# A change to a kernel

A Trainium2 kernel in raw Bass. Each change is traced through the code before it is run; then its result is given, and at the end why.

## The inputs

From the reference program:

~~~python
D_MODEL = 1024
BATCH = 1
SEQ = 512
DEPTH = 1
N_MEM = 256
XATTN_HEADS = 4
XATTN_HEAD_DIM = D_MODEL // XATTN_HEADS
D_FF = 2816
GLA_HEADS = 4
GLA_DK = 64
GLA_DV = 128
GLA_KEY_W = GLA_HEADS * GLA_DK
GLA_VAL_W = GLA_HEADS * GLA_DV
GATE_RANK = 16
GATE_TAU = 16.0
CHUNK = 64
CONV_W = 512
CONV_K = 3
D_MIX = GLA_VAL_W + CONV_W
EPS = 1e-6
IN_SPLITS = (GLA_KEY_W, GLA_KEY_W, GLA_VAL_W, GLA_VAL_W, GATE_RANK, GATE_RANK,
             CONV_W, CONV_W, CONV_W)
D_IN = sum(IN_SPLITS)
DEPTH_2 = 2
N_MIXERS = 2
N_META = 16
N_HEADS = 16
QK_NOPE_DIM = 64
QK_ROPE_DIM = 32
QK_HEAD_DIM = QK_NOPE_DIM + QK_ROPE_DIM
V_HEAD_DIM = 64
Q_LORA_RANK = 384
KV_LORA_RANK = 256
ROPE_THETA = 10000.0
Q_BLOCK = 128
POOL_WINDOWS = (2, 4, 8, 16)
N_POOL_GROUPS = len(POOL_WINDOWS)
POOL_GROUP_DIM = D_MODEL // N_POOL_GROUPS
CONV_WIDTH = 3
NORM_EPS = 1e-6
N_MLA_LAYERS = len(range(0, DEPTH_2, N_MIXERS))
N_POOL_LAYERS = DEPTH_2 - N_MLA_LAYERS
_drawn_inputs = setup_inputs
def setup_inputs(seed=0):
    out = dict(first_inputs(seed))
    for name, value in second_inputs(seed + 1).items():
        if name != "x":
            out[name + "_2"] = value
    return out
def setup_inputs(seed=0):
    import zlib
    import numpy as np
    out = dict(_drawn_inputs(seed))
    spreads = {}
    factors = {'ffn1_norm': 3.031,
     'gla_norm': 5.481,
     'conv_b': 3.444,
     'xattn_norm': 8.0,
     'mem_norm': 7.861,
     'ffn2_norm': 5.431,
     'ffn_conv_b_2': 5.291}
    for name, (base, spread) in spreads.items():
        noise = np.random.default_rng([zlib.crc32(name.encode()), seed]).standard_normal(out[name].shape)
        drawn = base * np.exp(spread * noise) if base else spread * noise
        out[name] = __import__('jax').numpy.asarray(drawn.astype(out[name].dtype))
    for name, factor in factors.items():
        out[name] = (out[name] * factor).astype(out[name].dtype)
    return out
~~~

## The kernel

This version passes the check below. Parts that the changes do not touch are left out, as marked.

~~~python
from contextlib import ExitStack
import numpy as np
import concourse.bass as bass
from concourse import mybir
F32 = mybir.dt.float32
F32R = mybir.dt.float32r
U32 = mybir.dt.uint32
ALU = mybir.AluOpType
ACT = mybir.ActivationFunctionType
AX = mybir.AxisListType
P = 128
D = 1024
KD = D // P
S1 = 512
# ... lines 15 to 17 left out
NEAR = META - 4
# ... lines 19 to 28 left out
MEM = 256
XH_HEADS, XHD = 4, 256
# ... lines 31 to 36 left out
RAW, SPLIT = 4, 2
# ... lines 38 to 91 left out
    def inc(self, ins, key):
        self.done += 1
        assert self.order[key] == self.done, (key, self.done)
        ins.then_inc(self.sem, 1)
    def wait(self, eng, key):
        eng.wait_ge(self.sem, self.order[key])
# ... lines 98 to 121 left out
def program(nc, ctx, A, out):
    def sb(name, shape, dt=F32, scope=ctx):
        return scope.enter_context(nc.sbuf_tensor(name, shape, dt))
# ... lines 125 to 159 left out
    x_in = sb("x_in", [P, S1 // P, D], scope=start)
    meta_in = sb("meta_in", [META, D], scope=start)
# ... lines 162 to 211 left out
    mix_o.close()
    xat = ExitStack()
    mem_in = sb("mem_in", [P, 2, D], scope=xat)
    m_hi = sb("m_hi", [P, KD, MEM], F32R, xat)
    m_lo = sb("m_lo", [P, KD, MEM], F32R, xat)
    m_acc = sb("m_acc", [P, MEM], scope=xat)
    m_sq = sb("m_sq", [P, 2, MEM], scope=xat)
    m_ms = sb("m_ms", [P, MEM + 2], scope=xat)
    m_sd = sb("m_sd", [P, MEM + 2], scope=xat)
    m_rn = sb("m_rn", [P, MEM + 2], scope=xat)
# ... lines 222 to 232 stand in the diff
    o_lo = sb("o_lo", [P, KD, S1], F32R, xat_o)
    sb("xat_o_room", [P, 4160], scope=xat_o)
    xo_hi = sb("xo_hi", [P, SLOT], F32R, xat_o)
    xo_lo = sb("xo_lo", [P, SLOT], F32R, xat_o)
    xat_o.close()
    mla = ExitStack()
    v4 = sb("v4", [P, 2, 5, 4 * VD], scope=mla)
    r_kv = sb("r_kv", [P, KPAD], scope=mla)
    ct = sb("ct", [P, S2], scope=mla)
    mst = sb("mst", [P, 16, 5, 3], scope=mla)
# ... lines 243 to 278 left out
    out_tok = sb("out_tok", [P, S1 // P, D], scope=end)
    f_sq = sb("f_sq", [P, 2, D], scope=end)
    f_gain = sb("f_gain", [P, 2, D], scope=end)
# ... lines 282 to 285 left out
    M_tok = flat(M)[:, 0:NT * D].rearrange("p (t d) -> p t d", t=NT)
    e_hi, e_lo = ([flat(t)[:, i * SLOT:(i + 1) * SLOT] for i in range(2)] for t in (XHI, XLO))
    gain_row = flat(sq)[:, 0:D]
    QA, QB = slice(0, QW[0]), slice(QW[0], S2)
    LIVE, LA = slice(NEAR, S2), slice(NEAR, QW[0])
# ... lines 291 to 301 left out
    unit_summed = sem("unit_summed")
    unit_read = sem("unit_read")
# ... lines 304 to 343 left out
    act_x = Signal(sem("act_x"))
    dve_x = Signal(sem("dve_x"))
# ... lines 346 to 376 left out
    def ffn_units(wg, wu, wd, u_tile0, by_row=False, straight_end=False, seven=False):
        segs = []
        gv, uv = by_tile(wg, 0, KD), by_tile(wu, 0, KD)
        for f0, n in SEVEN_PARTS if seven else PARTS:
# ... lines 381 to 393 left out
            if by_row:
                row = wd.rearrange("(f k p) m -> f p k m", p=P, k=1)
                if f0 + n < FT:
                    segs.append(Loop(2, [Unit(1, D, lambda i, k=f0 + j: row[k + 4 * i]) for j in range(4)]))
                else:
                    segs += [Unit(1, D, lambda i, k=f0 + j: row[k]) for j in range(n)]
# ... lines 400 to 420 left out
    for hf in range(2):
        xat_units += [straight(w_kv[2 * P * i:2 * P * (i + 1), D + 512 * hf:D + 512 * (hf + 1)]
# ... lines 423 to 445 left out
    phase("xat", xat_units)
# ... lines 447 to 466 left out
    XAT_HELD = PHASE["xat"] + 3 * KD + 2
# ... lines 468 to 480 left out
        at = PHASE[name] + 2 * SEVEN_PARTS[0][1] + KD
# ... lines 482 to 522 left out
    def hi_lo_pieces(n, it, u, part):
        r, s_hi, dst = n % RAW, slot(n, it)[0], slot(n, it)[part]
        if u.form == "kv":
            v = raw[:, r, 0:u.kt * u.cols].rearrange("p (g t m) -> p g t m", t=2, m=NOPE)
            half = u.kt * u.cols // 2
            cut = [slice(t * half, (t + 1) * half) for t in range(2)]
            return [(dst[:, c].rearrange("p (g m) -> p g m", m=NOPE), v[:, :, t, :],
                     s_hi[:, c].rearrange("p (g m) -> p g m", m=NOPE)) for t, c in enumerate(cut)]
        if u.form is None:
            w = u.kt * u.cols
            cut = (slice(0, w // 2), slice(w // 2, w))
# ... lines 534 to 577 left out
    def seven_place(z, v, i):
# ... lines 579 to 581 left out
        s, c = (z.n + (r - 4) // 2) % SPLIT, slice(r % 2 * 512, (r % 2 + 1) * 512)
# ... lines 583 to 598 left out
    HALF_A, HALF_B = slice(0, 256), slice(256, 512)
# ... lines 600 to 614 left out
    def dve_low(dve, n, i, steps=1):
        dve.wait_ge(hi_done, halves(n, 0, 0, i + 1))
        d, r, h = hi_lo_pieces(n, 0, FLAT[n], 1)[i]
        nc.vector.tensor_tensor(d, r, h.bitcast(F32), ALU.subtract).then_inc(lo_done, steps)
    def pool_unit(pool, n, it, u):
        if n in seven_of:
            z = seven_of[n]
            v, second = divmod(n - z.n, 2)
            for i in ((3, 6) if second else (0,)):
                s_hi, s_lo = seven_place(z, v, i)
                seven_hi_wait(pool, z, v, i)
                ins = nc.gpsimd.tensor_tensor(s_lo, seven_source(z, v, i), s_hi.bitcast(F32), ALU.subtract)
# ... lines 627 to 634 left out
        for i, (d, r, h) in enumerate(pieces):
            if u.form is None or i == 0:
                pool.wait_ge(hi_done, halves(n, it, 0, i + 1 if u.form is None else 2))
            ins = nc.gpsimd.tensor_tensor(d, r, h.bitcast(F32), ALU.subtract)
# ... lines 639 to 642 left out
    def act_hi(act, n, it, u):
# ... lines 644 to 650 left out
        for d, r, _ in hi_lo_pieces(n, it, u, 0):
            ins = nc.scalar.activation(d, r, ACT.Copy)
# ... lines 653 to 670 left out
    def hidden_cols(blk):
        at = LAST_AT if blk == 3 else 0
        return slice(at, at + width(blk))
# ... lines 674 to 683 left out
    def pe_unit(pe, n, it, u, ahi, alo, outs, ready=None, cols0=0, signal=True, wait=True, ks=None, lows=True):
# ... lines 685 to 689 left out
        for k in ks or range(u.kt):
# ... lines 691 to 698 left out
            for ps, c, w in outs:
                nc.tensor.matmul(ps, wh, ahi(k)[:, c:c + w], start=(k == 0), stop=False)
            for ps, c, w in outs:
                nc.tensor.matmul(ps, wh, alo(k)[:, c:c + w], start=False, stop=False)
            for ps, c, w in outs:
                ins = nc.tensor.matmul(ps, wl, ahi(k)[:, c:c + w], start=False, stop=(k == u.kt - 1))
# ... lines 705 to 709 left out
    def pe_norm(pe, s, pair, blk):
        pe.wait_ge(acc_done, KD * s + KD)
        for ps, c, w in outs_of(pair, blk):
            ins = nc.tensor.matmul(ps, ones, acc[:, c:c + w], start=True, stop=True)
        return ins
    def pe_square(pe, s, pair, blk, k):
        pe.wait_ge(sq_done, KD * s + k + 1)
        for ps, c, w in outs_of(pair, blk):
            ins = nc.tensor.matmul(ps, ones, sq[:, k % 2, c:c + w], start=(k == 0), stop=(k == KD - 1))
# ... lines 719 to 756 left out
    def act_split(act, d, m, j, blk, gain):
        nc.scalar.activation(hi_in(d, m, blk), xt(m, blk), ACT.Identity, scale=gain(m)).then_inc(x_hi, 1)
# ... lines 759 to 762 left out
    def dve_split(dve, d, m, blk, gain):
        dve.wait_ge(x_hi, m + (KD * d + 1))
        nc.vector.scalar_tensor_tensor(lo_in(d, m, blk), xt(m, blk), gain(m), hi_in(d, m, blk).bitcast(F32), ALU.mult,
                                       ALU.subtract).then_inc(x_lo, 1)
# ... lines 767 to 783 left out
    def act_rsqrt(act, dst, v):
        act_link(act, nc.scalar.activation(dst, v, ACT.Ln))
        return nc.scalar.activation(dst, dst, ACT.Exp, scale=-0.5)
# ... lines 787 to 790 left out
    def dve_norm(dve, link, s, pair, blk, rc=0):
# ... lines 792 to 796 left out
        if rc:
            link(nc.vector.tensor_scalar(ms[:, w:w + rc], PS[pair][:, 1, 0:rc], 1.0 / D, EPS, ALU.mult, ALU.add))
        total = PS[3][:, 1, :] if s == S_FFN1 else psv(pair, blk)
        nc.vector.tensor_scalar(sv(ms[:, 0:w], blk), total, 1.0 / D, EPS, ALU.mult, ALU.add).then_inc(norm_ms, 1)
# ... lines 801 to 825 left out
    def act_start(act):
# ... lines 827 to 832 left out
        x_ready_act.inc(nc.scalar.activation(x_tile(1), x_bank(1), ACT.Copy), ("x", 1))
# ... lines 834 to 924 left out
    def pe_row_product(m, k, t, c, start, stop):
        s_hi, s_lo = slot(m, 0)
        ps, cs = PS[tile_pair(t)][:, c, :], slice(c * 512, (c + 1) * 512)
# ... lines 928 to 1078 left out
        ins = nc.scalar.activation(seven_place(z, v, i)[0], seven_source(z, v, i), ACT.Copy)
# ... lines 1080 to 1086 left out
    def act_seven(act, z):
        g0 = z.inv * FT + z.f0
        def snap(v, which, i):
# ... lines 1090 to 1093 left out
            nc.scalar.activation(SNAP[which], c if which == 1 else a, ACT.Copy).then_inc(st_snap, 1)
# ... lines 1095 to 1112 left out
        def split(v, a):
            act.wait_ge(hid_prod, g0 + v + a)
            nc.scalar.activation(h_hi[:, v - 1 + a, 0:S1], hidden_bank(z, a), ACT.Copy).then_inc(hid_hi, 1)
        for v in range(z.nt):
            for i in range(7):
# ... lines 1118 to 1135 left out
                elif i == 1:
                    seven_prod_wait(act, z, v, 0)
                    act.wait_ge(raw_loaded[z.end % RAW], 16 * (z.end // RAW + 1))
                    for d, r, _ in hi_lo_pieces(z.end, 0, FLAT[z.end], 0):
                        nc.scalar.activation(d, r, ACT.Copy).then_inc(hi_done, 1)
# ... lines 1141 to 1146 left out
    def act_forms(act, z, k):
        act.wait_ge(xf_ready, 4 * z.inv + k + 1)
        nc.scalar.activation(z.t_hi[:, :, k, :], forms_at(k), ACT.Copy).then_inc(xf_hi, 1)
    def act_normed(act, z, k):
        act.wait_ge(unit_summed, z.n - KD)
        nc.scalar.activation(z.b_hi[:, k:k + 5:4, 0:S1], M[:, k:k + 5:4, 0:S1], ACT.Copy).then_inc(xf_hi, 1)
# ... lines 1153 to 1155 left out
    def act_ffn(act, name, blk, inv, s, after):
# ... lines 1157 to 1159 left out
        for pi, (f0, nt) in enumerate(SEVEN_PARTS if blk == 1 else PARTS):
# ... lines 1161 to 1179 left out
            def up(it, n=n, pi=pi, f0=f0, count=count):
                for a in range(2):
# ... lines 1182 to 1217 left out
                    nc.scalar.activation(h_hi[:, a + 2 * it, hidden_cols(blk)], hid[:, 0:w], ACT.Copy).then_inc(hid_hi, 1)
# ... lines 1219 to 1272 left out
    def dve_seven_low(dve, z, v, i):
        s_hi, s_lo = seven_place(z, v, i)
        seven_hi_wait(dve, z, v, i)
        nc.vector.tensor_tensor(s_lo, seven_source(z, v, i), s_hi.bitcast(F32), ALU.subtract).then_inc(st_lo_dve, 1)
# ... lines 1277 to 1281 left out
    def dve_seven(dve, z):
# ... lines 1283 to 1292 left out
        def second_b(v):
            out_wait(v, 4, 2)
            nc.vector.scalar_tensor_tensor((UP_TILES if v % 2 else GATE_TILES)[1][:, HALF_B], seven_banks(z, v)[0], -1.0, SNAP[1],
                                           ALU.mult, ALU.subtract).then_inc(st_out, 1)
# ... lines 1297 to 1309 left out
        def low(v, a):
            dve.wait_ge(hid_hi, g0 + v + a)
            nc.vector.tensor_tensor(h_lo[:, v - 1 + a, 0:S1], hidden_bank(z, a), h_hi[:, v - 1 + a, 0:S1].bitcast(F32),
                                    ALU.subtract).then_inc(hid_lo, 1)
# ... lines 1314 to 1340 left out
    def dve_forms(dve, link, z, k, gain):
# ... lines 1342 to 1349 left out
        nc.vector.scalar_tensor_tensor(t[:, 3, :], t[:, 1, :], -1.0, b21, ALU.mult, ALU.subtract).then_inc(xf_ready, 1)
    def dve_forms_low(dve, z, k):
        dve.wait_ge(xf_hi, 8 * z.inv + k + 1)
        nc.vector.tensor_tensor(z.t_lo[:, :, k, :], forms_at(k), z.t_hi[:, :, k, :].bitcast(F32), ALU.subtract).then_inc(xf_lo, 1)
    def dve_normed_low(dve, z, k):
        dve.wait_ge(xf_hi, 8 * z.inv + 4 + k + 1)
        nc.vector.tensor_tensor(z.b_lo[:, k:k + 5:4, 0:S1], M[:, k:k + 5:4, 0:S1], z.b_hi[:, k:k + 5:4, 0:S1].bitcast(F32),
                                ALU.subtract).then_inc(xf_lo, 1)
# ... lines 1358 to 1370 left out
    def dve_ffn(dve, link, name, blk, inv, s, after):
# ... lines 1372 to 1381 left out
        for pi, (f0, nt) in enumerate(SEVEN_PARTS if blk == 1 else PARTS):
# ... lines 1383 to 1398 left out
            def up(it, n=n, f0=f0, pi=pi, nt=nt):
                for a in range(2):
# ... lines 1401 to 1418 left out
                    nc.vector.tensor_tensor(h_lo[:, a + 2 * it, hidden_cols(blk)], hid[:, 0:w],
                                            h_hi[:, a + 2 * it, hidden_cols(blk)].bitcast(F32), ALU.subtract).then_inc(hid_lo, 1)
# ... lines 1421 to 1438 left out
            def down(it, n=n, pi=pi, n_down=n_down):
                next_seven = seven_of.get(n + KD)
                for j in range(4):
# ... lines 1442 to 1449 left out
                    ps = psv((n + j) % 4, blk)
                    if pi:
                        dve.wait_ge(unit_read, later(n_down, it, j + 1))
                    if blk == 1:
                        nc.vector.scalar_tensor_tensor(xt(m, 1), ps, 0.5, xt(m, 1), ALU.mult, ALU.add).then_inc(unit_read, 1)
                    elif pi == 0:
                        nc.vector.tensor_copy(sv(M[:, m, 0:w], blk), ps).then_inc(unit_read, 1)
                    else:
                        nc.vector.tensor_tensor(sv(M[:, m, 0:w], blk), ps, sv(M[:, m, 0:w], blk), ALU.add).then_inc(unit_read, 1)
# ... lines 1459 to 1474 left out
    def act_out(act):
        def square(t, c):
            dve_end.wait(act, ("f", t, c))
            cs = slice(c * 512, (c + 1) * 512)
# ... lines 1479 to 1483 left out
        def x_rows(t, pair):
            turned.wait(act, ("x_out", t))
            act_end.inc(nc.scalar.activation(by_half(out_tok[:, t, :]), PS[pair][:, :, :], ACT.Copy), ("x_out", t))
# ... lines 1487 to 1502 left out
    def dve_out(dve, link):
        def added(t, c):
# ... lines 1505 to 1508 left out
            cs = slice(c * 512, (c + 1) * 512)
# ... lines 1510 to 1512 left out
        def mean(t):
            act_end.wait(dve, ("q", t, 1))
            link(nc.vector.tensor_tensor(f_sum[:, t, 2:3], f_sum[:, t, 0:1], f_sum[:, t, 1:2], ALU.add))
            dve_end.inc(nc.vector.tensor_scalar(ms[:, t:t + 1], f_sum[:, t, 2:3], 1.0 / D, EPS, ALU.mult, ALU.add), ("ms", t))
        def scale(t):
# ... lines 1518 to 1521 left out
        def rows_out(t, c):
            cs = slice(c * 512, (c + 1) * 512)
# ... lines 1524 to 1529 left out
        scale(0)
# ... lines 1531 to 1535 left out
        scale(1)
# ... lines 1537 to 1541 left out
        scale(2)
# ... lines 1543 to 1546 left out
        scale(3)
# ... lines 1548 to 1563 left out
    SIDE = [PS[i][:, 1, :] for i in range(4)]
    MIXO_ORDER = [4, 5, 6, 7, 0, 1, 2, 3]
    def side_of(i, c):
        return SIDE[2 * (i % 2) + c % 2][:, c // 2 * GDV:(c // 2 + 1) * GDV]
    def pe_mixer(pe):
# ... lines 1569 to 1584 left out
        for i in range(4):
            ins = nc.tensor.matmul(SIDE[i], gate_w[:, i * P:(i + 1) * P], zz[:, :], start=True, stop=True)
# ... lines 1587 to 1591 left out
        for i in range(4):
            m = n + 5 + i
            s = m % SPLIT
            for kk in range(2):
# ... lines 1596 to 1598 left out
                for t in range(4):
                    xh, xl = H(k)[:, t * P:(t + 1) * P], L(k)[:, t * P:(t + 1) * P]
                    nc.tensor.matmul(SIDE[t], xh, wh, start=(k == 0), stop=False)
                    nc.tensor.matmul(SIDE[t], xh, wl, start=False, stop=False)
                    ins = nc.tensor.matmul(SIDE[t], xl, wh, start=False, stop=(k == KD - 1))
# ... lines 1604 to 1609 left out
        for i in range(4):
            for t in range(4):
                ins = nc.tensor.transpose(SIDE[i][:, t * P:(t + 1) * P], t3[:, i, t * P:(t + 1) * P], ident)
# ... lines 1613 to 1629 left out
        def scores(h):
# ... lines 1631 to 1635 left out
            for d in range(2):
                i = 2 * d + h // 2
                for t in range(4):
                    ins = nc.tensor.matmul(SIDE[2 * (h % 2) + d][:, t * P:(t + 1) * P], k_in[p0:p0 + GDK, i, t * P:(t + 1) * P],
# ... lines 1640 to 1662 left out
        def output_norm(h):
            act_mix.wait(pe, ("osq", h))
            dve_mix.wait(pe, ("att", 2 if h < 2 else 3))
            pe_mix.inc(nc.tensor.matmul(SIDE[h], ones, osq[h], start=True, stop=True), ("osum", h))
# ... lines 1667 to 1687 left out
        for at in range(KD):
# ... lines 1689 to 1716 left out
    def pe_memory(pe, k):
        if k >= 4:
            act_x.wait(pe, ("msq", k - 4))
            dve_x.wait(pe, ("mlo", k - 4))
        for t in range(2):
            ins = nc.tensor.transpose(SIDE[k % 4][:, t * P:(t + 1) * P], mem_in[:, t, k * P:(k + 1) * P], ident)
        pe_x.inc(ins, ("mt", k))
    def pe_memory_sum(pe):
        dve_x.wait(pe, ("macc", KD - 1))
        nc.tensor.matmul(SIDE[3][:, 0:MEM], ones, m_acc[:, :], start=True, stop=True)
        for t in range(2):
            ins = nc.tensor.matmul(SIDE[3][:, MEM + t:MEM + t + 1], m_acc[:, t * P:(t + 1) * P], ones[:, 0:1],
                                   start=True, stop=True)
        pe_x.inc(ins, "msum")
    def act_memory(act, m):
        for k in memory_tiles(m):
            pe_x.wait(act, ("mt", k))
            act_x.inc(nc.scalar.activation(m_hi[:, k, :], SIDE[k % 4][:, 0:MEM], ACT.Identity, scale=G_MEM(k)), ("mhi", k))
            if k >= 2:
                dve_x.wait(act, ("macc", k - 2))
            act_x.inc(nc.scalar.activation(m_sq[:, k % 2, :], SIDE[k % 4][:, 0:MEM], ACT.Square), ("msq", k))
        if m == KD - 1:
            dve_x.wait(act, "mms")
            act_x.inc(act_rsqrt(act, m_sd[:, :], m_ms[:, :]), "msd")
    def dve_memory(dve, link, m):
        for k in memory_tiles(m):
            act_x.wait(dve, ("msq", k))
            dve_x.inc(nc.vector.scalar_tensor_tensor(m_lo[:, k, :], SIDE[k % 4][:, 0:MEM], G_MEM(k), m_hi[:, k, :].bitcast(F32),
                                                     ALU.mult, ALU.subtract), ("mlo", k))
            if k == 0:
                dve_x.inc(nc.vector.tensor_copy(m_acc[:, :], m_sq[:, 0, :]), ("macc", k))
            else:
                dve_x.wait(dve, ("macc", k - 1))
                dve_x.inc(nc.vector.tensor_tensor(m_acc[:, :], m_acc[:, :], m_sq[:, k % 2, :], ALU.add), ("macc", k))
        if m == KD - 2:
            pe_x.wait(dve, "msum")
            dve_x.inc(nc.vector.tensor_scalar(m_ms[:, :], SIDE[3][:, 0:MEM + 2], 1.0 / D, EPS, ALU.mult, ALU.add), "mms")
        if m == KD - 1:
            act_x.wait(dve, "msd")
            newton(link, m_rn[:, :], m_ms[:, :], m_rt[:, :], m_sd[:, :], lambda ins: dve_x.inc(ins, "mrn"))
    def pe_out_tile(pe, n, ahi, alo, blk, at):
        k, (sh, sl) = MIXO_ORDER[at], slot(n, 0)
        wh, wl = sh[:, k * P:(k + 1) * P], sl[:, k * P:(k + 1) * P]
        for ps, c, w in outs_of(n % 4, blk):
            nc.tensor.matmul(ps, wh, ahi(k)[:, c:c + w], start=(at == 0), stop=False)
            nc.tensor.matmul(ps, wh, alo(k)[:, c:c + w], start=False, stop=False)
            ins = nc.tensor.matmul(ps, wl, ahi(k)[:, c:c + w], start=False, stop=(at == KD - 1))
# ... lines 1764 to 1768 left out
    def act_mixer(act):
# ... lines 1770 to 1779 left out
        for i in range(3):
            dve_mix.wait(act, ("min", i))
            link(nc.scalar.activation(t1[:, i, :], SIDE[i], ACT.Abs, bias=gb[i]))
        dve_mix.wait(act, ("min", 3))
        act_mix.inc(nc.scalar.activation(t1[:, 3, :], SIDE[3], ACT.Abs, bias=gb[3]), "abs")
        act_mix.wait(act, "abs")
        act_mix.inc(nc.scalar.activation(t1[:, :, :], t1[:, :, :], ACT.Exp, scale=-1.0), "exp")
# ... lines 1787 to 1790 left out
        act_mix.inc(nc.scalar.activation(t3[:, :, :], t1[:, :, :], ACT.Exp, scale=1.0 / 16), "eq")
        hi_to(act, n + 8)
        dve_mix.wait(act, "diff")
        link(nc.scalar.activation(dec[:, :, :], tot[:, :, :], ACT.Exp, scale=1.0 / 16))
        act_mix.inc(nc.scalar.activation(t2[:, :, :], t2[:, :, :], ACT.Exp, scale=1.0 / 16), "es")
        act_mix.wait(act, "eq")
        act_mix.inc(nc.scalar.activation(t1[:, :, :], t1[:, :, :], ACT.Exp, scale=-1.0 / 16), "ek")
# ... lines 1798 to 1803 left out
        for i in range(4):
            pe_mix.wait(act, ("kt", i))
            act_mix.inc(nc.scalar.activation(kst_tok[:, i, :, :], SIDE[i].rearrange("p (t f) -> p t f", t=4), ACT.Copy),
                        ("ktc", i))
        hi_to(act, n + 18)
        for j in range(4):
            hi_to(act, n + 17 + j + 2)
            dve_mix.wait(act, ("u", j))
            act_mix.inc(nc.scalar.activation(cv[:, j, :], cu[:, j, 1:S1 + 1], ACT.Identity,
                                             scale=column("conv_w", (0, 1), j), bias=column("conv_b", 0, j)), ("tap", j))
# ... lines 1814 to 1820 left out
        def split(h):
            dve_mix.wait(act, ("y", h))
            nc.scalar.activation(hi(h, 1), o_gla[:, h % 2, :], ACT.Copy).then_inc(x_hi, 1)
# ... lines 1824 to 1832 left out
        for j in range(4):
            dve_mix.wait(act, ("c", j))
            nc.scalar.activation(hi(4 + j, 1), cv[:, j, :], ACT.Copy).then_inc(x_hi, 1)
# ... lines 1836 to 1863 left out
    def dve_mixer(dve, link):
# ... lines 1865 to 1879 left out
        for i in range(4):
            dve_mix.inc(nc.vector.tensor_scalar(t2[:, i, :], SIDE[i], column("gate_fwd_b" if i < 2 else "gate_bwd_b", 0, i % 2),
# ... lines 1882 to 1886 left out
        link(nc.vector.tensor_tensor(t2[:, :, :], t2[:, :, :], t1[:, :, :], ALU.subtract))
        reset = const[:, C_RST:C_RST + S1]
        for i in range(4):
            rev = slice(None) if i < 2 else slice(None, None, -1)
# ... lines 1891 to 1897 left out
        dve_mix.inc(nc.vector.tensor_tensor(t2[:, :, :].rearrange("p i (c t) -> p (i c) t", t=CHUNK),
                                            tot[:, :, :].rearrange("p i c -> p (i c)").to_broadcast([P, 4 * NCH, CHUNK]),
                                            t1[:, :, :].rearrange("p i (c t) -> p (i c) t", t=CHUNK), ALU.subtract), "diff")
# ... lines 1901 to 1915 left out
        for t in range(4):
            nc.vector.tensor_scalar(v_tok[:, t, :], SIDE[t], rn[:, S1 + t:S1 + t + 1], None, ALU.mult).then_inc(unit_read, 1)
# ... lines 1918 to 1966 left out
        def masked(h):
# ... lines 1968 to 1970 left out
            for d in range(2):
                mask = const[:, (C_MF, C_MB)[d]:(C_MF, C_MB)[d] + P].bitcast(U32)
                for t in range(4):
                    ins = nc.vector.copy_predicated(att[:, h % 2, d, t * P:(t + 1) * P], mask,
                                                    SIDE[2 * (h % 2) + d][:, t * P:(t + 1) * P])
# ... lines 1976 to 1978 left out
        def lower(h):
            src = o_gla[:, h % 2, :] if h < 4 else cv[:, h - 4, :]
            dve.wait_ge(x_hi, KD * D_MIXO + MIXO_ORDER.index(h) + 1)
            nc.vector.tensor_tensor(lo(h, 1), src, hi(h, 1).bitcast(F32), ALU.subtract).then_inc(x_lo, 1)
        def mean(h):
            pe_mix.wait(dve, ("osum", h))
            dve_mix.inc(nc.vector.tensor_scalar(OMS[h], SIDE[h], 1.0 / GDV, EPS, ALU.mult, ALU.add), ("oms", h))
# ... lines 1986 to 2019 left out
        normed(2)
        mean(3)
        lower(2)
        normed(3)
        lower(3)
        dve_out_units(dve, n + W_OUT, S_XAT, beside=lambda m: dve_memory(dve, link, m))
    VALUES_AT = {5: 0, 9: 1, 12: 2, 16: 3}
    pe_x.declare(*[("mt", k) for k in range(KD)], "msum",
                 *[y for x in range(12) for y in ([("t", x - 1)] if x else []) + [("s", x)]
                   + ([("pv", VALUES_AT[x], dt) for dt in range(2)] if x in VALUES_AT else [])],
# ... lines 2030 to 2040 stand in the diff
    XV = [PS[2][:, 1, :], PS[3][:, 1, :]]
    def pe_xat(pe):
        n = PHASE["xat"]
        H, L = (lambda k: hi(k, 1)), (lambda k: lo(k, 1))
        MHI, MLO = (lambda k: m_hi[:, k, :]), (lambda k: m_lo[:, k, :])
        for j in range(KD):
            pe_unit(pe, n + j, 0, FLAT[n + j], MHI, MLO, [(PS[(n + j) % 4][:, 0, 0:MEM], 0, MEM)],
                    (lambda k: dve_x.wait(pe, ("mlo", k))) if j == 0 else None)
        dve_x.wait(pe, "mrn")
        for j in range(KD):
            m = n + KD + j
            s, hf = m % SPLIT, j // 4
            for kk in range(2):
# ... lines 2054 to 2056 left out
                for t in range(2):
                    xh, xl = m_hi[:, k, t * P:(t + 1) * P], m_lo[:, k, t * P:(t + 1) * P]
                    nc.tensor.matmul(SIDE[2 * hf + t], xh, wh, start=(k == 0), stop=False)
                    nc.tensor.matmul(SIDE[2 * hf + t], xh, wl, start=False, stop=False)
                    ins = nc.tensor.matmul(SIDE[2 * hf + t], xl, wh, start=False, stop=(k == KD - 1))
            ins.then_inc(unit_summed, 1)
        n += 2 * KD
        pe.wait_ge(unit_read, n - KD)
        def score(i):
            h, t = i // 4, i % 4
            pe.wait_ge(unit_read, n + 2 * h + 2)
            if i >= 2:
                act_x.wait(pe, ("p", i - 2))
            for kk in range(2):
                ins = nc.tensor.matmul(XS[i % 2], xq[:, 2 * h + kk, t * P:(t + 1) * P], xk[:, 2 * h + kk, :],
                                       start=(kk == 0), stop=(kk == 1))
            pe_x.inc(ins, ("s", i))
# ... lines 2074 to 2091 stand in the diff
                pe.wait_ge(norm_ms, S_XAT + 1)
            else:
                turn(x - 1)
            score(x)
            if x in VALUES_AT:
                values(VALUES_AT[x])
        def query(j):
            def ready(k):
                if j == 0:
                    pe.wait_ge(x_lo, KD * D_XAT + k + 1)
                if j >= 2 and k == KD // 2:
# ... lines 2103 to 2130 left out
        score(15)
        out_part(1, range(2, 4))
        turn(14)
        out_part(0, range(4, 6))
        turn(15)
        out_part(1, range(4, 6))
        values(3)
        out_part(0, range(6, 7))
        out_part(1, range(6, 7))
        out_part(0, range(7, 8))
# ... lines 2141 to 2153 stand in the diff
        def probs(i):
            dve_x.wait(act, ("max", i))
            if i >= 3:
                pe_x.wait(act, ("t", i - 3))
            act_x.inc(nc.scalar.activation(xp[:, i % 3, :], XS[i % 2], ACT.Exp, bias=xst[:, i, 0:1],
                                           accum_out=xst[:, i, 1:2]), ("p", i))
        def turned_copy(i):
            h, t = i // 4, i % 4
# ... lines 2162 to 2168 stand in the diff
                pe_x.wait(act, ("pv", h, dt))
                nc.scalar.activation(o_hi[:, 2 * h + dt, :], XV[dt], ACT.Copy).then_inc(x_hi, 1)
        for x in range(12):
            if x % 2:
                hi_to(act, n + 4 + x // 2)
            if x:
                turned_copy(x - 1)
            probs(x)
            if x in (5, 9):
                upper(VALUES_AT[x])
# ... lines 2179 to 2188 left out
        turned_copy(15)
        upper(3)
        act_out_units(act, n + KD, S_FFN2, D_FFN2, G_FFN2)
    def dve_xat(dve, link):
        n = PHASE["xat"]
        dve_x.wait(dve, "mrn")
        for j in range(KD):
            dve.wait_ge(unit_summed, n + j + 1)
            nc.vector.tensor_tensor(xk[:, j, :], PS[(n + j) % 4][:, 0, 0:MEM], m_rn[:, 0:MEM], ALU.mult).then_inc(unit_read, 1)
            dve_split(dve, D_XAT, j, 1, G_XAT)
        for hf in range(2):
# ... lines 2200 to 2208 stand in the diff
            dve.wait_ge(unit_summed, n + j + 1)
            nc.vector.scalar_tensor_tensor(xq[:, j, :], XQ[j], float(XHD ** -0.5), rn[:, 0:S1], ALU.mult,
                                           ALU.mult).then_inc(unit_read, 1)
        def maximum(i):
            pe_x.wait(dve, ("s", i))
            dve_x.inc(nc.vector.tensor_reduce(xst[:, i, 0:1], XS[i % 2], AX.X, ALU.max, negate=True), ("max", i))
        def scaled(i):
# ... lines 2216 to 2221 stand in the diff
                nc.vector.tensor_tensor(o_lo[:, 2 * h + dt, :], XV[dt], o_hi[:, 2 * h + dt, :].bitcast(F32),
                                        ALU.subtract).then_inc(x_lo, 1)
        query(0)
        query(1)
        for x in range(11):
# ... lines 2227 to 2247 stand in the diff
        return fin_g[:, m:m + 1] if static(m) else fin_g[:, bass.ds(m, 1)]
    def act_fin_split(act, m, j):
        if static(m) and m == 0:
            act.wait_ge(cols_ready, 4)
            nc.scalar.activation(XHI[:, :, 0:META], meta_t[:, :, :], ACT.Copy).then_inc(meta_hi, 1)
        nc.scalar.activation(XHI[:, m, META:S2], xt(m, 1), ACT.Identity, scale=fin_gain(m)).then_inc(x_hi, 1)
        act_square(act, S_FIN, m, j, xt(m, 1), S1)
    def dve_fin_split(dve, m, j):
        if static(m) and m == 0:
            dve.wait_ge(meta_hi, 1)
            nc.vector.tensor_tensor(XLO[:, :, 0:META], meta_t[:, :, :], XHI[:, :, 0:META].bitcast(F32),
                                    ALU.subtract).then_inc(meta_lo, 1)
        dve.wait_ge(x_hi, m + (KD * D_MLA + 1))
        nc.vector.scalar_tensor_tensor(XLO[:, m, META:S2], xt(m, 1), fin_gain(m), XHI[:, m, META:S2].bitcast(F32), ALU.mult,
                                       ALU.subtract).then_inc(x_lo, 1)
        dve_acc(dve, S_FIN, m, j, S1)
    def act_fin(act):
        for k in range(KD):
# ... lines 2266 to 2268 left out
            nc.scalar.activation(sq[:, k % 2, 0:S1], xt(k, 1), ACT.Square, scale=G_FIN(k)).then_inc(sq_done, 1)
# ... lines 2270 to 2272 left out
    def dve_fin(dve, link):
        dve.wait_ge(norm_sum, len([x for x in range(S_FIN + 1) if x not in PE_SUMMED]))
        fin_sum = PS[(PHASE["mla"] + 2) % 4][:, 0, :]
        nc.vector.tensor_scalar(fin_ms, fin_sum, 1.0 / D, EPS, ALU.mult, ALU.add).then_inc(norm_ms, 1)
# ... lines 2277 to 2289 left out
        nc.vector.scalar_tensor_tensor(two(ms[:, 0:S2]), psv((PHASE["mla"] + 3) % 4, 2), 1.0 / D, two(ms[:, 0:S2]), ALU.mult,
# ... lines 2291 to 2320 left out
        at = [("k", (a, c)) for a in range(2) for c in range(2)] + [("v", (0, 1)), ("v", (2, 3)), ("v", (4,))]
# ... lines 2322 to 2349 left out
        at = JOBS.index(job)
# ... lines 2351 to 2405 left out
    def dve_mla_order():
        o = [("max", 0, j) for j in GROUPS[0] + GROUPS[1]] + [("pn",) + at for at in SCALED_FIRST]
        o += [("max", 1, j) for j in GROUPS[0]] + [("pn", 1, 4)]
        for x in range(len(SEQ)):
# ... lines 2410 to 2412 left out
            o += [("pn",) + at for at in scaled_at(x)]
# ... lines 2414 to 2429 left out
    def pe_mla(pe):
        n = PHASE["mla"]
        for j in range(6):
# ... lines 2433 to 2438 left out
            def ready(k, j=j):
# ... lines 2440 to 2443 left out
                if j == 5 and k == 2:
                    pe.wait_ge(unit_read, n + 4)
                    dve_m.wait(pe, ("cacc", 2))
                    for ps, c, w in outs_of(0, 2):
                        ins = nc.tensor.matmul(ps, ones, acc[:, c:c + w], start=True, stop=True)
# ... lines 2449 to 2455 left out
        for ps, c, w in outs_of(1, 2):
            nc.tensor.matmul(ps, ones, r_kv[:, c:c + w], start=True, stop=True)
# ... lines 2458 to 2467 left out
        for ps, c, w in outs_of(3, 2):
            ins = nc.tensor.matmul(ps, const[NOPE:, C_DUP:C_DUP + P], q4[NOPE:, 1, c:c + w], start=True, stop=True)
# ... lines 2470 to 2499 left out
        pe_h.inc(pe_out_half(pe, n, 1, 0, ks=range(KD - 1, KD)), ("oa", 1))
# ... lines 2501 to 2569 left out
        s, bank = m % SPLIT, job_bank(job)
# ... lines 2571 to 2610 left out
        at = 512 * (h % 2) if j < 4 else 0
        return TURN[:, at:at + (j + 1) * P]
    def pe_turn(pe, x):
        h, j = SEQ[x]
        dve_m.wait(pe, ("pn", h, j))
# ... lines 2616 to 2644 left out
    def evacuated(part):
        return (slice(0, 400), PS[3][:, 0, 0:400]) if part == 0 else (slice(400, S2), PS[3][:, 1, 0:P])
    HI_AT = {5: 4, 9: 5, 19: 6}
    HELD_AT = {73: 2, 74: 3, 76: 4, 77: 5, 79: 6}
    A_HALF, B_HALF = slice(0, CW), slice(CW, S2)
# ... lines 2650 to 2654 left out
    dve_h.declare(*[("aa", j) for j in range(KD)], "msa",
                  *[(a, k - d) for k in range(KD + 2) for a, d in (("ps", 0), ("la", 1), ("pa", 0), ("ah", 2)) if 0 <= k - d < KD],
                  "msha")
    def act_mla(act):
        n = PHASE["mla"]
        hi_to(act, n + 4)
        for t in range(5):
# ... lines 2662 to 2665 left out
            act_m.inc(nc.scalar.activation(h, cq[:, t % 3, :], ACT.Identity, scale=g), ("chi", t))
# ... lines 2667 to 2676 left out
        for i in range(8):
            ins = nc.scalar.activation(two(k8[NOPE:, i, :]), PS[3][NOPE:, :, 0:CW], ACT.Copy)
# ... lines 2679 to 2687 left out
        def turned_copy(x):
# ... lines 2689 to 2693 left out
            act_m.inc(nc.scalar.activation(pt[:, x % 4, 0:j + 1, 0:nq], turn_at(x).rearrange("p (i q) -> p i q", q=P)[:, :, 0:nq],
                                           ACT.Copy), ("tc", x))
        def upper(p, part):
            at, src = evacuated(part)
            pe_m.wait(act, ("pv", NI * p if part else NI * p + NI - 1))
            act_m.inc(nc.scalar.activation(XHI[:, p, at], src, ACT.Copy), ("oh", p, part))
        act.wait_ge(mla_zero, 1)
        for at in PROBS_FIRST:
# ... lines 2702 to 2715 left out
    def act_mla_out(act, n):
# ... lines 2717 to 2721 left out
        nc.scalar.activation(two(M[:, 0, :]), psv(out_pair(0), 2), ACT.Identity, scale=gain(0)).then_inc(unit_read, 1)
        for j in range(1, KD):
# ... lines 2724 to 2729 left out
            act_h.inc(nc.scalar.activation(M[:, j, A_HALF], src, ACT.Identity, scale=gain(j)), ("ma", j))
        def out_b(j):
# ... lines 2732 to 2735 left out
            nc.scalar.activation(M[:, j, B_HALF], src, ACT.Identity, scale=gain(j)).then_inc(unit_read, 1)
        def split_a(k):
            dve_h.wait(act, ("pa", k))
            act_h.inc(nc.scalar.activation(XHI[:, k, A_HALF], X[:, k, A_HALF], ACT.Identity, scale=G_FPRE[0](k)), ("ha", k))
# ... lines 2740 to 2763 left out
        for k in range(KD):
            act.wait_ge(post_added, k + 1)
            nc.scalar.activation(XHI[:, k, B_HALF], X[:, k, B_HALF], ACT.Identity, scale=G_FPRE[0](k)).then_inc(x_hi, 1)
# ... lines 2767 to 2769 left out
    def dve_mla(dve, link):
        n = PHASE["mla"]
        R = rn[:, 0:S2]
        for t in range(5):
# ... lines 2774 to 2779 left out
            dve_m.inc(nc.vector.scalar_tensor_tensor(l, cq[:, t % 3, :], g, h.bitcast(F32), ALU.mult, ALU.subtract), ("clo", t))
# ... lines 2781 to 2826 left out
        def scaled(h, j):
            act_m.wait(dve, ("p", h, j))
            link(nc.vector.reciprocal(mst[:, h, j, 2:3], mst[:, h, j, 1:2]))
            dve_m.inc(nc.vector.tensor_scalar(prob(h, j), prob(h, j), mst[:, h, j, 2:3], None, ALU.mult), ("pn", h, j))
        def lower(p, part):
            at, src = evacuated(part)
            act_m.wait(dve, ("oh", p, part))
            dve_m.inc(nc.vector.tensor_tensor(XLO[:, p, at], src, XHI[:, p, at].bitcast(F32), ALU.subtract), ("ol", p, part))
# ... lines 2835 to 2860 left out
    def dve_mla_out(dve, link):
# ... lines 2862 to 2884 left out
        for k in range(KD + 2):
            if k < KD:
                dve_h.inc(nc.vector.tensor_tensor(post_t[:, k % 3, A_HALF], M[:, k, A_HALF], rn[:, A_HALF], ALU.mult), ("ps", k))
# ... lines 2888 to 2891 left out
            if k < KD:
                dve_h.wait(dve, ("ps", k))
# ... lines 2894 to 2911 left out
        for k in range(KD + 2):
# ... lines 2913 to 2920 left out
            if k >= 2:
                dve.wait_ge(x_hi, KD * D_CF0 + k - 1)
                nc.vector.scalar_tensor_tensor(XLO[:, k - 2, B_HALF], X[:, k - 2, B_HALF], G_FPRE[0](k - 2),
                                               XHI[:, k - 2, B_HALF].bitcast(F32), ALU.mult, ALU.subtract).then_inc(x_lo, 1)
# ... lines 2925 to 2934 left out
        bank, r = job_bank(job), []
# ... lines 2936 to 3018 left out
    def pe_join(pe):
# ... lines 3020 to 3088 left out
        def mix(k):
# ... lines 3090 to 3096 left out
            for ps, c, w in outs_of(mix_pair(k), 3):
                own = slice(16 + NEAR + c, 16 + NEAR + c + w)
# ... lines 3099 to 3117 left out
        (first_out, _, wa), (second_out, at, wb) = outs_of(3, 3)
# ... lines 3119 to 3150 left out
        for ps, c, w in outs_of((n + 3) % 4, 3):
# ... lines 3152 to 3297 left out
    def dve_join(dve, link, n_down):
# ... lines 3299 to 3323 left out
        def post_a(k):
# ... lines 3325 to 3331 left out
            if k < KD:
                dve_q.wait(dve, ("ps", k))
# ... lines 3334 to 3353 left out
        def low_b(k):
            dve.wait_ge(x_hi, KD * D_POOL + k + 1)
            nc.vector.scalar_tensor_tensor(XLO[:, k, QB], X[:, k, QB], G_PRE[1](k), XHI[:, k, QB].bitcast(F32), ALU.mult,
                                           ALU.subtract).then_inc(x_lo, 1)
# ... lines 3358 to 3478 left out
        for k in range(KD + 1):
# ... lines 3480 to 3487 left out
            if k == 1:
                dve.wait_ge(x_hi, KD * D_CF1 + 1)
                nc.vector.scalar_tensor_tensor(XLO[:, 0, S3 // 2:S3], X[:, 0, QB], G_FPRE[1](0), XHI[:, 0, S3 // 2:S3].bitcast(F32),
                                               ALU.mult, ALU.subtract).then_inc(x_lo, 1)
# ... lines 3492 to 3598 left out
~~~

## The check

Each version is built for the chip and then run in the instruction-level simulator with its race detector on. The run must end, and the outputs must be finite and agree with the reference within bounds. A version can fail by a data race, a semaphore race, a deadlock, NaN or inf, wrong values, a read of memory that it has not written, or a refusal by the build. The simulator fills memory that was never written with NaN and refuses most reads of bytes that still belong to an earlier tile.

## Change 1, to the kernel above

~~~diff
--- before.py
+++ after.py
@@ -222,11 +222,13 @@
     m_rt = sb("m_rt", [P, MEM + 2], scope=xat)
     sb("xat_room", [P, 248], scope=xat)
     xk = sb("xk", [P, KD, MEM], scope=xat)
-    xv = sb("xv", [P, 2, D], scope=xat)
+    xv_hi = sb("xv_hi", [P, 2, D], F32R, xat)
     xq = sb("xq", [P, KD, S1], scope=xat)
     xp = sb("xp", [P, 3, MEM], scope=xat)
-    xpt = sb("xpt", [P, 2, 2, S1], scope=xat)
+    xpt_hi = sb("xpt_hi", [P, 2, 2, S1], F32R, xat)
     xst = sb("xst", [P, 16, 4], scope=xat)
+    xv_lo = sb("xv_lo", [P, 2, D], F32R, xat)
+    xpt_lo = sb("xpt_lo", [P, 2, 2, S1], F32R, xat)
     xat.close()
     xat_o = ExitStack()
     o_hi = sb("o_hi", [P, KD, S1], F32R, xat_o)
@@ -2030,11 +2032,13 @@
                  ("s", 12), ("t", 11), ("s", 13), ("t", 12), ("s", 14), ("pv", 2, 0), ("pv", 2, 1), ("t", 13), ("s", 15),
                  ("t", 14), ("t", 15), ("pv", 3, 0), ("pv", 3, 1))
     act_x.declare(*[(a, k) for k in range(KD) for a in ("mhi", "msq")], "msd",
+                  *[("vh", hf, t, c) for hf in range(2) for t in range(2) for c in range(2)],
                   *[y for x in range(12) for y in ([("tc", x - 1)] if x else []) + [("p", x)]],
                   ("p", 12), ("tc", 11), ("p", 13), ("tc", 12), ("p", 14), ("tc", 13), ("p", 15), ("tc", 14), ("tc", 15))
     dve_x.declare(*[(a, k) for k in range(KD) for a in ("mlo", "macc")], "mms", "mrn",
-                  *[(a, i) for i in range(11) for a in ("max", "pn")], ("max", 11), ("max", 12), ("pn", 11), ("max", 13),
-                  ("pn", 12), ("max", 14), ("pn", 13), ("pn", 14), ("max", 15), ("pn", 15))
+                  *[y for i in range(11) for y in [("max", i)] + ([("tl", i - 1)] if i else []) + [("pn", i)]],
+                  ("max", 11), ("tl", 10), ("max", 12), ("pn", 11), ("max", 13), ("tl", 11), ("pn", 12), ("max", 14), ("tl", 12),
+                  ("pn", 13), ("pn", 14), ("max", 15), ("tl", 13), ("pn", 15), ("tl", 14), ("tl", 15))
     XS = [PS[0][:, 0, 0:MEM], PS[0][:, 1, 0:MEM]]
     XT = PS[1][:, 1, 0:MEM]
     XQ = [PS[1 + j % 3][:, 0, :] for j in range(KD)]
@@ -2074,18 +2078,22 @@
         def turn(i):
             dve_x.wait(pe, ("pn", i))
             if i:
-                act_x.wait(pe, ("tc", i - 1))
+                dve_x.wait(pe, ("tl", i - 1))
             for mt in range(2):
                 ins = nc.tensor.transpose(XT[:, mt * P:(mt + 1) * P], xp[:, i % 3, mt * P:(mt + 1) * P], ident)
             pe_x.inc(ins, ("t", i))
         def values(h):
-            act_x.wait(pe, ("tc", 4 * h + 3))
+            dve_x.wait(pe, ("tl", 4 * h + 3))
             if h:
                 pe.wait_ge(x_lo, KD * D_XATO + 2 * h)
             for dt in range(2):
                 for mt in range(2):
-                    ins = nc.tensor.matmul(XV[dt], xv[:, mt, h * XHD + dt * P:h * XHD + (dt + 1) * P],
-                                           xpt[:, h % 2, mt, :], start=(mt == 0), stop=(mt == 1))
+                    own = slice(h * XHD + dt * P, h * XHD + (dt + 1) * P)
+                    vh, vl = xv_hi[:, mt, own], xv_lo[:, mt, own]
+                    ph, pl = xpt_hi[:, h % 2, mt, :], xpt_lo[:, h % 2, mt, :]
+                    nc.tensor.matmul(XV[dt], vh, ph, start=(mt == 0), stop=False)
+                    nc.tensor.matmul(XV[dt], vh, pl, start=False, stop=False)
+                    ins = nc.tensor.matmul(XV[dt], vl, ph, start=False, stop=(mt == 1))
                 pe_x.inc(ins, ("pv", h, dt))
         def beside(x):
             if x == 0:
@@ -2141,13 +2149,25 @@
         out_part(1, range(7, 8))
         for j in range(2, KD):
             pe_unit(pe, n_o + j, 0, FLAT[n_o + j], lambda k: o_hi[:, k, :], lambda k: o_lo[:, k, :], outs_of((n_o + j) % 4, 1))
+    def side_quarter(hf, t, c):
+        return SIDE[2 * hf + t][:, c * 256:(c + 1) * 256], (slice(None), t, slice(hf * 512 + c * 256, hf * 512 + (c + 1) * 256))
     def act_xat(act):
         n = PHASE["xat"]
+        def value_high(n, hf):
+            act.wait_ge(unit_summed, n + KD + 4 * hf + 4)
+            dve_x.wait(act, "mrn")
+            for t in range(2):
+                for c in range(2):
+                    ps, at = side_quarter(hf, t, c)
+                    act_x.inc(nc.scalar.activation(xv_hi[at], ps, ACT.Copy, scale=m_rn[:, MEM + t:MEM + t + 1]), ("vh", hf, t, c))
         act.wait_ge(unit_summed, n)
         for j in range(2 * KD):
             if j < KD:
                 act_split(act, D_XAT, j, j, 1, G_XAT)
             hi_to(act, n + j + 2)
+            if j == KD + 4:
+                value_high(n, 0)
+        value_high(n, 1)
         n += 2 * KD
         act_sqrt(act, S_XAT, S1)
         hi_to(act, n + 3)
@@ -2162,7 +2182,7 @@
             pe_x.wait(act, ("t", i))
             if h >= 2:
                 pe_x.wait(act, ("pv", h - 2, 1))
-            act_x.inc(nc.scalar.activation(xpt[:, h % 2, :, t * P:(t + 1) * P], XT.rearrange("p (m q) -> p m q", m=2),
+            act_x.inc(nc.scalar.activation(xpt_hi[:, h % 2, :, t * P:(t + 1) * P], XT.rearrange("p (m q) -> p m q", m=2),
                                            ACT.Copy), ("tc", i))
         def upper(h):
             for dt in range(2):
@@ -2200,9 +2220,10 @@
             dve.wait_ge(unit_summed, n + KD + 4 * hf + 4)
             for t in range(2):
                 for c in range(2):
-                    nc.vector.tensor_scalar(xv[:, t, hf * 512 + c * 256:hf * 512 + (c + 1) * 256],
-                                            SIDE[2 * hf + t][:, c * 256:(c + 1) * 256], m_rn[:, MEM + t:MEM + t + 1], None,
-                                            ALU.mult).then_inc(unit_read, 1)
+                    ps, at = side_quarter(hf, t, c)
+                    act_x.wait(dve, ("vh", hf, t, c))
+                    nc.vector.scalar_tensor_tensor(xv_lo[at], ps, m_rn[:, MEM + t:MEM + t + 1], xv_hi[at].bitcast(F32), ALU.mult,
+                                                   ALU.subtract).then_inc(unit_read, 1)
         n += 2 * KD
         dve_norm(dve, link, S_XAT, (n + 3) % 4, 1)
         def query(j):
@@ -2216,6 +2237,12 @@
             act_x.wait(dve, ("p", i))
             link(nc.vector.reciprocal(xst[:, i, 2:3], xst[:, i, 1:2]))
             dve_x.inc(nc.vector.tensor_scalar(xp[:, i % 3, :], xp[:, i % 3, :], xst[:, i, 2:3], None, ALU.mult), ("pn", i))
+        def turned_low(i):
+            h, t = i // 4, i % 4
+            act_x.wait(dve, ("tc", i))
+            at = (slice(None), h % 2, slice(None), slice(t * P, (t + 1) * P))
+            dve_x.inc(nc.vector.tensor_tensor(xpt_lo[at], XT.rearrange("p (m q) -> p m q", m=2), xpt_hi[at].bitcast(F32),
+                                              ALU.subtract), ("tl", i))
         def lower(h):
             for dt in range(2):
                 dve.wait_ge(x_hi, KD * D_XATO + 2 * h + dt + 1)
@@ -2227,21 +2254,29 @@
             if x % 2:
                 query(2 + x // 2)
             maximum(x)
+            if x:
+                turned_low(x - 1)
             scaled(x)
             if x in (5, 9):
                 lower(VALUES_AT[x])
         query(7)
         maximum(11)
+        turned_low(10)
         maximum(12)
         scaled(11)
         maximum(13)
+        turned_low(11)
         scaled(12)
         maximum(14)
+        turned_low(12)
         scaled(13)
         scaled(14)
         maximum(15)
         lower(2)
+        turned_low(13)
         scaled(15)
+        turned_low(14)
+        turned_low(15)
         lower(3)
         dve_out_units(dve, n + KD, S_FFN2, D_FFN2, G_FFN2)
     def fin_gain(m):
~~~

### Trace

1. The hunks in order.
   - Buffers: `xv` becomes `xv_hi` (F32R, same place) and `xpt` becomes `xpt_hi`. `xv_lo` and `xpt_lo` are appended after `xst`.
   - `act_x` gains eight `("vh", hf, t, c)` keys. `dve_x` gains sixteen `("tl", i)` keys.
   - PE: `turn` and `values` wait on `tl` instead of `tc`. The value product becomes three F32R matmuls into `XV[dt]`.
   - ACT: `side_quarter` and `value_high` read `SIDE[0..3]` and write `xv_hi`. `turned_copy` writes `xpt_hi`.
   - DVE: the value loop writes `xv_lo` after `vh`. `turned_low` reads `XT` and writes `xpt_lo`.

2. Space and overlays. `xv_hi` and `xpt_hi` keep their 8192 bytes each, so `xq`, `xp` and `xst` keep their offsets. Up to `xst` the scope holds 77056 bytes; the two low buffers add 16384, giving 93440. `o_hi` and `o_lo` still cover bytes 0 to 32768, ending below `xk`, so the overlay with `xat_o` does not move. The base of the scope is left out, so a total cannot be formed. Earlier and later owners of the bytes of the two low buffers are also mostly in omitted lines.

3. Do the signal orders match the assertion in `inc`? On ACT, `msd` is raised at the end of `act_memory`. `value_high(n, 0)` then gives `vh` 0,0,0 / 0,0,1 / 0,1,0 / 0,1,1, and `value_high(n, 1)` the other four, before `p 0`. This is the declared order. On DVE the loop gives max 0, pn 0, then max 1, tl 0, pn 1, up to max 10, tl 9, pn 10. The tail is max 11, tl 10, max 12, pn 11, max 13, tl 11, pn 12, max 14, tl 12, pn 13, pn 14, max 15, tl 13, pn 15, tl 14, tl 15. It matches key for key.

4. Can the loop deadlock on the new waits? For x = 1, DVE runs `maximum(1)`, `turned_low(0)`, `scaled(1)`. `turned_low(0)` needs `tc 0`, which needs `t 0`, issued by PE before score 1. `scaled(1)` already needs `p 1`, which ACT issues after `tc 0`. For x = 5, `tl 4` sits in the same place before `pn 5`, and `values(0)` needs `tl 3`, already required by `turn(4)`. At x = 10, `tl 9` precedes `pn 10`, which needs `p 10` after `tc 9`. The new wait is always dominated by the `p` wait that follows it, so no loop cycle appears.

5. The tail. `tl 11` needs `t 11`, whose `pn 11` and `tl 10` come earlier on DVE. `tl 12` needs `t 12`, satisfied by `pn 12` and `tl 11`. `turn(14)` needs `tl 13`, which stands after `lower(2)`, and `lower(2)` waits for `upper(2)` on ACT. If `upper(2)` stood after `turned_copy(14)` there would be a cycle. That ACT line is among those left out, so this stays open and carries no verdict. `tl 14` follows `pn 15`, which needs only `p 15`. `turn(15)` then has both waits, and `values(3)` waits on `tl 15`.

6. Is `xpt_lo` overwritten early? For i = 8, h = 2 reuses plane 0, last read by `values(0)`. `turned_copy(8)` waits `("pv", 0, 1)`, and `turned_low(8)` waits `tc 8`. `turn(i)` waits `tl(i-1)`, which follows `tc(i-1)`, so `XT` is not rewritten under either reader. The two reads of `XT` are themselves ordered by the `tc` wait. The chain through `tc` protects both buffers.

7. Operands. The matmuls take F32R on both sides. The start flag is set only on `vh × ph` at mt = 0; hi·hi, hi·lo and lo·hi are summed, and stop falls on mt = 1. ACT takes a per-partition `scale` from `m_rn`, already waited through `mrn`. The DVE instruction has one PSUM tensor, one SBUF tensor and a pointer scalar. Its result is ps·m_rn − hi, which is the residual of the ACT product.

8. ACT's new wait. After j = 12 it waits for `unit_summed` to reach n + 12, so units through index 11 are done. Their highs were made by earlier `hi_to` calls. `value_high(n, 1)` waits n + 16 after `hi_to(n + 17)`. Nothing here needs a later ACT instruction.

9. Can ACT and DVE be in the same PSUM bank in the value split? `side_quarter(0, 0, 0)` is `SIDE[0][:, 0:256]` and `side_quarter(0, 0, 1)` is `SIDE[0][:, 256:512]`. `SIDE[0]` is `PS[0][:, 1, :]`, 512 fp32, which is 2 KiB: one bank. ACT raises `vh 0,0,0` and goes straight to the second quarter with no wait on DVE. DVE waits only `act_x.wait(dve, ("vh", 0, 0, 0))`, then reads the first quarter.

10. So ACT's read of columns 256 to 511 and DVE's read of 0 to 255 have no order between them, in one bank and all quadrants. The Trainium skill's PSUM page says any two different engines on the same bank and quadrant collide, ScalarE read with VectorE read at disjoint columns included, and colliding readers get wrong data. DVE comes to this loop when `unit_summed` reaches n + 12, about when ACT does, and each read is a few hundred cycles, so overlap is likely. It recurs for t = 1 and for hf = 1 in `SIDE[2]` and `SIDE[3]`. Moving from t = 0 to t = 1 changes banks and is harmless; the two quarters of one bank are not.

11. Do the other ACT and DVE pairs share this pattern? In `dve_memory` DVE waits `("msq", k)`, the last ACT read of that bank, not `mhi`. `maximum` and `probs` on `XS` are ordered by `max`. `upper` and `lower` move per whole bank. The value split is the printed place where one engine follows the other within a bank.

12. Weighing. The signal orders, slot reuse and arithmetic hold on the printed lines. The unordered same-bank reads in the value split come first in time and are likely on any ordinary schedule. What remains uncertain is whether the detector treats two reads as a bank conflict; the cycle through `upper(2)` is only possible. The forecast is a PSUM bank conflict in `SIDE[0]` between `value_high` and the `xv_lo` instruction.

Verdict before the run: it fails with a data race (chance of passing: 42 in 100).

### Result

The version failed with a data race.

~~~text
PsumBankConflict: PSUM bank conflict (core 0): DVE READ(PS0) and the earlier Activation READ(PS0) both use PSUM bank 1, partitions 0-31, and nothing orders them: the earlier instruction is Activation instruction #526 and engine DVE is only synchronized with Activation instructions through #525.
Prior Instruction I-3886 : ACT Activation out=[dt.float32r@xv_hi_set+256:[[2048, 128], [1, 256]]] in=[dt.float32@PS0_set+768:[[1024, 128], [1, 256]], 0, dt.float32@m_rn_set+256:[[258, 128], [1, 1]], 0] func=ActivationFunctionType.Copy  update:S[act_x]++1
Current Instruction I-22459 : DVE TensorScalarPtr wait:S[act_x]>=18 out=[dt.float32r@xv_lo_set:[[2048, 128], [1, 256]]] in=[dt.float32@PS0_set+512:[[1024, 128], [1, 256]], dt.float32@m_rn_set+256:[[258, 128], [1, 1]], dt.float32@xv_hi_set:[[2048, 128], [1, 256]]] op0=AluOpType.mult reverse0=False op1=AluOpType.subtract reverse1=False apply_transpose=False is_tensor_scalar_addr=False is_scalar_tensor_tensor=True is_tensor_tensor_scan=False negate_second_output=False  update:S[unit_read]++1
~~~

## Trying a fix

Steps 9 and 10 found it: DVE's `wait:S[act_x]>=18` is `vh 0,0,0`, while Activation #526 reads `PS0_set+768`, the second quarter of `SIDE[0]`, bank 1. DVE must wait for that bank's last ACT read, `("vh", hf, t, 1)`, which also mends `SIDE[1]` to `SIDE[3]`.

~~~diff
--- before.py
+++ after.py
@@ -2222,5 +2222,5 @@
                 for c in range(2):
                     ps, at = side_quarter(hf, t, c)
-                    act_x.wait(dve, ("vh", hf, t, c))
+                    act_x.wait(dve, ("vh", hf, t, 1))
                     nc.vector.scalar_tensor_tensor(xv_lo[at], ps, m_rn[:, MEM + t:MEM + t + 1], xv_hi[at].bitcast(F32), ALU.mult,
                                                    ALU.subtract).then_inc(unit_read, 1)
~~~

DVE now enters a value bank only after both ACT quarters of it are read; ACT's next reads are in another bank. ACT waits on no DVE read here, so no cycle arises, and no count or byte of space changes. The risk is a fault the race hid: a cycle through the left-out place of `upper(2)`, or an overlay of the low buffers. Its likely place beside `probs(15)` favours a pass. Chance of passing: 77 in 100.

The patched version passed the check.

The run confirms that waiting for `("vh", hf, t, 1)` orders both ACT quarter reads before DVE enters that bank, and that nothing else fails the check; the patched version was not run on a chip. It cures the fault in all four value banks. What it gives up is the overlap inside one bank, which is the fault itself. The `c = 0` keys stay raised but unwaited. The place of `upper(2)` beside `probs(15)` was a guess at left-out lines.

## Why change 1 failed

The rule comes from the message and the Trainium skill's PSUM page alike: ScalarE and VectorE must be ordered within one PSUM bank and quadrant, even when both only read and the columns are disjoint.

Before the change DVE alone read these banks in the value loop.

A chip would be harmed whenever the reads overlap, which is likely: the page reports PSUM_COLLISION and wrong data for such a pair (this kernel not run on a chip).

The trace in hindsight. Steps 9 and 10 decided it, and both hold. Step 3's key orders, step 2's totals 77056 and 93440 and step 8's waits n + 12 and n + 16 recount correctly.

Step 12's doubt whether the detector objects to two reads is settled: it does. Step 5 left open a cycle through `upper(2)`, on a left-out line; the patched version keeps the order of `lower(2)` and `turned_low(13)` and ends, so there is none. Step 2's unseen owners of the added 16384 bytes gave no fault in that run either.

To carry over. When a second engine starts to use a PSUM bank that another engine uses piecewise, check that a wait, on either side, orders every pair of their accesses that share a quadrant of that bank, and not merely those to the same piece; disjoint columns and read-only access do not excuse the overlap.
